# A change to a kernel

A Trainium2 kernel in Tile. Each change is traced through the code before it is run; then its result is given, and at the end why.

## The inputs

From the reference program:

~~~python
D_MODEL = 2048
BATCH = 1
SEQ = 128
DEPTH = 1
DEC_BATCH = 1
DEC_SEQ = 512
PAST_LEN = 256
GRID_W = 64
HEAD_DIM = 128
ATTN_WIDTH = D_MODEL // 2
NA_HEADS = ATTN_WIDTH // HEAD_DIM
POOL_WIDTH = D_MODEL - ATTN_WIDTH
POOL_GROUPS = 4
POOL_GROUP_WIDTH = POOL_WIDTH // POOL_GROUPS
POOL_WINDOWS = (2, 4, 8, 16)
MIX_WIDTH = ATTN_WIDTH + POOL_WIDTH
IN_WIDTH = 3 * ATTN_WIDTH + POOL_WIDTH
WIN_R_MAX = 8
WIN_C = 16
STRIP_C = 2 * WIN_C
Q_BLOCK = 128
D_FF = ((8 * D_MODEL + 3 * 256 - 1) // (3 * 256)) * 256
EPS = 1e-6
NEG = -1e30
kernel_name = "hybrid_natten_poolmix_flow_step"
_drawn_inputs = setup_inputs
def setup_inputs(seed: int = 0) -> dict:
    key = jax.random.key(seed)
    ks = jax.random.split(key, 24)
    f32 = jnp.float32
    def nrm(k, shape, scale):
        return jax.random.normal(k, shape, f32) * scale
    def gain(k, shape):
        return 1.0 + 0.05 * jax.random.normal(k, shape, f32)
    return {
        "x_prompt": nrm(ks[0], (BATCH, SEQ, D_MODEL), 1.0),
        "x_sample": nrm(ks[1], (DEC_BATCH, DEC_SEQ, D_MODEL), 1.0),
        "cache_k": nrm(ks[2], (DEC_BATCH, DEPTH, PAST_LEN, NA_HEADS, HEAD_DIM), 1.0),
        "cache_v": nrm(ks[3], (DEC_BATCH, DEPTH, PAST_LEN, NA_HEADS, HEAD_DIM), 1.0),
        "c": nrm(ks[4], (DEC_BATCH, D_MODEL), 1.0),
        "c_ctx": nrm(ks[5], (D_MODEL,), 1.0),
        "w_ada": nrm(ks[6], (DEPTH, D_MODEL, 6 * D_MODEL), 0.5 * D_MODEL ** -0.5),
        "b_ada": nrm(ks[7], (DEPTH, 6 * D_MODEL), 0.02),
        "norm1_g": gain(ks[8], (DEPTH, D_MODEL)),
        "w_in": nrm(ks[9], (DEPTH, D_MODEL, IN_WIDTH), D_MODEL ** -0.5),
        "q_norm_g": gain(ks[10], (DEPTH, HEAD_DIM)),
        "k_norm_g": gain(ks[11], (DEPTH, HEAD_DIM)),
        "rpb": nrm(ks[12], (DEPTH, NA_HEADS, 2 * WIN_R_MAX - 1, 2 * WIN_C - 1), 0.1),
        "w_pool": nrm(ks[13], (DEPTH, POOL_GROUPS, POOL_GROUP_WIDTH, POOL_GROUP_WIDTH), POOL_GROUP_WIDTH ** -0.5),
        "pool_scale": gain(ks[14], (DEPTH, POOL_WIDTH)),
        "out_norm_attn_g": gain(ks[15], (DEPTH, ATTN_WIDTH)),
        "out_norm_pool_g": gain(ks[16], (DEPTH, POOL_WIDTH)),
        "w_out": nrm(ks[17], (DEPTH, MIX_WIDTH, D_MODEL), MIX_WIDTH ** -0.5),
        "norm2_g": gain(ks[18], (DEPTH, D_MODEL)),
        "w_gate": nrm(ks[19], (DEPTH, D_MODEL, D_FF), D_MODEL ** -0.5),
        "w_up": nrm(ks[20], (DEPTH, D_MODEL, D_FF), D_MODEL ** -0.5),
        "w_down": nrm(ks[21], (DEPTH, D_FF, D_MODEL), D_FF ** -0.5),
    }
def setup_inputs(seed=0):
    import zlib
    import numpy as np
    out = dict(_drawn_inputs(seed))
    spreads = {}
    factors = {'q_norm_g': 7.568,
     'rpb': 7.637,
     'pool_scale': 5.6,
     'out_norm_attn_g': 5.533,
     'out_norm_pool_g': 5.673,
     'norm2_g': 4.224}
    for name, (base, spread) in spreads.items():
        noise = np.random.default_rng([zlib.crc32(name.encode()), seed]).standard_normal(out[name].shape)
        drawn = base * np.exp(spread * noise) if base else spread * noise
        out[name] = __import__('jax').numpy.asarray(drawn.astype(out[name].dtype))
    for name, factor in factors.items():
        out[name] = (out[name] * factor).astype(out[name].dtype)
    return out
~~~

## The kernel

This version passes the check below. Parts that the changes do not touch are left out, as marked.

~~~python
from contextlib import ExitStack
from types import SimpleNamespace
import concourse.bass as bass
import concourse.tile as tile
from concourse import mybir
from concourse.masks import make_identity
from concourse._compat import with_exitstack
F32 = mybir.dt.float32
F32R = mybir.dt.float32r
BF16 = mybir.dt.bfloat16
AF = mybir.ActivationFunctionType
ALU = mybir.AluOpType
AX = mybir.AxisListType
ENG = mybir.EngineType
PSUM = bass.MemoryType.PSUM
P = 128
D = 2048
NKT = D // P
NKP = NKT // 2
NT = 5
TOK = NT * P
HB = TOK // 2
HX = HB + 2
SMP = 512
HEADS = 8
DH = 128
AW = 1024
FF = 5632
NPAIR = FF // 256
# ... lines 30 to 35 left out
RPB_H = 15 * 31
RPB_PAD = 16
RW = 265
# ... lines 39 to 42 left out
def tile_hybrid_step(
# ... lines 44 to 52 left out
    w_ada: bass.AP,
# ... lines 54 to 61 left out
    y_prompt: bass.AP,
    y_sample: bass.AP,
    new_k: bass.AP,
    new_v: bass.AP,
):
# ... lines 67 to 71 left out
    def token_ap(sample, prompt, t, c0, cn):
        if t == NT - 1:
            return dram_ap(prompt, c0, [[D, P], [1, cn]])
        return dram_ap(sample, t * 16 * D + c0, [[D, 16], [GRID_W * D, ROWS], [1, cn]])
# ... lines 76 to 80 left out
    const = ctx.enter_context(tc.tile_pool(name="const", bufs=1))
    dram = ctx.enter_context(tc.tile_pool(name="dram", bufs=1, space=bass.MemoryType.DRAM))
    cp = ctx.enter_context(tc.tile_pool(name="cp", bufs=1, side="right", reuse_waits="tile"))
# ... lines 84 to 86 left out
    def c_tile(i):
        return cp.tile([P, 2 * HX], F32, tag=f"c{i}", name=f"c{i}", bufs=1)
    def quarters(tiles, w):
        return [t[:, h * w : h * w + w] for t in tiles for h in range(2)]
# ... lines 91 to 93 left out
    x2_s = dram.tile([NKT, P, TOK], F32, name="x2_s")
    c_s = dram.tile([P, NKT, 32], F32, name="c_s")
    x_s = dram.tile([NKT, P, TOK], F32, name="x_s")
    h2_s = dram.tile([NKT, P, TOK], F32, name="h2_s")
    yh_s = dram.tile([NPAIR, P, 7, HB], F32, name="yh_s")
    yl_s = dram.tile([NPAIR, P, 7, HB], F32, name="yl_s")
# ... lines 100 to 107 left out
    c4 = wp.tile([P, NKT, 32], F32, name="c4")
    nc.vector.memset(c4, 0.0)
    for s, v in ((0, V_C), (1, V_CC)):
        nc.scalar.activation(c4[:, :, s], vec[:, v : v + NKT], AF.Silu)
    nc.sync.dma_start(c_s, c4)
    gs = {1: const.tile([P, NKT, 2], F32, name="gs1"), 2: const.tile([P, NKT, 2], F32, name="gs2")}
    sh = {1: const.tile([P, NKT, 2], F32, name="sh1"), 2: const.tile([P, NKT, 2], F32, name="sh2")}
    gate_c = {2: const.tile([P, NKT, 2], F32, name="g1c"), 5: const.tile([P, NKT, 2], F32, name="g2c")}
    gk = const.tile([P, 2], F32, name="gk")
    nc.vector.tensor_scalar(gk[:, 0:1], vec[:, V_QG : V_QG + 1], DH**-0.5, None, op0=ALU.mult)
    nc.vector.tensor_tensor(gk[:, 1:2], gk[:, 0:1], vec[:, V_KG : V_KG + 1], op=ALU.mult)
    def rstd(out, ss, n, width):
        nc.vector.tensor_scalar(out, ss, 1.0 / width, EPS, op0=ALU.mult, op1=ALU.add)
        nc.gpsimd.tensor_tensor(out, out, nhalf[:, :n], op=ALU.pow)
    def load_k(w, k0, nk, c0, cn, raw):
        nc.sync.dma_start(
            raw.rearrange("p (k n) -> p k n", k=nk),
            w[k0 * P : (k0 + nk) * P, c0 : c0 + cn].rearrange("(k p) n -> p k n", p=P),
        )
        return raw
    def split(raw):
        hi = wp.tile([P, 512], F32R, tag="whi", name="whi", bufs=4)
        lo = wp.tile([P, 512], F32R, tag="wlo", name="wlo", bufs=4)
        nc.scalar.copy(hi, raw)
        nc.gpsimd.tensor_tensor(lo, raw, hi.bitcast(F32), op=ALU.subtract)
        return hi, lo
    def mm3(out, xhi, xlo, whi, wlo, first, last):
        mm(out, lhsT=xhi, rhs=whi, start=first, stop=False)
        mm(out, lhsT=xhi, rhs=wlo, start=False, stop=False)
        mm(out, lhsT=xlo, rhs=whi, start=False, stop=last)
    def finish_mod(which, k0, n, scale, shift, sh_vec, sc_vec):
        v_n = V_N1 if which == 1 else V_N2
        if scale is not None:
            bsc = vec[:, V_BADA + sc_vec * NKT + k0 :][:, :n].unsqueeze(2).broadcast_to([P, n, 2])
            gain = vec[:, v_n + k0 :][:, :n].unsqueeze(2).broadcast_to([P, n, 2])
            dst = gs[which][:, k0 : k0 + n, :]
            nc.vector.tensor_tensor(dst, scale, bsc, op=ALU.add)
            nc.vector.scalar_tensor_tensor(dst, dst, 1.0, gain, op0=ALU.add, op1=ALU.mult)
        if shift is not None:
            bsh = vec[:, V_BADA + sh_vec * NKT + k0 :][:, :n].unsqueeze(2).broadcast_to([P, n, 2])
            nc.vector.tensor_tensor(sh[which][:, k0 : k0 + n, :], shift, bsh, op=ALU.add)
    h_hi = [hp.tile([P, TOK], F32R, name=f"hhi{k}") for k in range(NKT)]
    h_lo = [hp.tile([P, TOK], F32R, name=f"hlo{k}") for k in range(NKT)]
    sp_cm, sp = pool("start")
    pp_cm, pp = pool("start_ps", space=PSUM)
    vacc = [[vc.tile([P, 512], F32, name=f"v{t}{vb}") for vb in range(2)] for t in range(NT)]
# ... lines 154 to 162 stand in the diff
                    w_ada[k * P : (k + nk) * P, c0 : c0 + m].rearrange("(k p) n -> p k n", p=P),
                )
            for kt in range(k, k + nk):
                j = kt % 4
                mm(
                    acc[32 * j : 32 * j + 32, 0 : 2 * m],
                    lhsT=c4[:, kt, :],
                    rhs=raw[:, kt - k, :],
                    start=kt < 4,
                    stop=kt >= NKT - 4,
                    tile_position=(0, 32 * j),
                )
            yield
        au = c_tile(2 + flip)
        nc.scalar.copy(au[:, 0 : 2 * m], acc[:, 0 : 2 * m])
        yield
        tr = pp.tile([P, 512], F32, tag="ada", name="tr", bufs=2)
        for q in range(2 * n):
            nc.tensor.transpose(tr[:, q * P : (q + 1) * P], au[:, q * P : (q + 1) * P], ident)
        red = sp.tile([P, 4, 2], F32, tag="red", name="red", bufs=2)
        nc.vector.tensor_reduce(
            red[:, 0 : 2 * n, :],
            tr[:, 0 : 2 * m].rearrange("p (c j s) -> p c s j", c=2 * n, j=4)[:, :, 0:2, :],
            axis=AX.X,
            op=ALU.add,
        )
        finish_mod(1, k0, n, red[:, 0:n, :], red[:, n : 2 * n, :], 0, 1)
    def turn(kt):
        ps_s = pp.tile([P, 512], F32, tag="tp", name="ps_s")
        ps_p = pp.tile([P, P], F32, tag="tq", name="ps_p")
        for t in range(4):
            nc.tensor.transpose(ps_s[:, t * P : (t + 1) * P], xn[t][:, kt * P : (kt + 1) * P], ident)
        nc.tensor.transpose(ps_p, xn[4][:, kt * P : (kt + 1) * P], ident)
        h = c_tile(kt % 2)[:, 0:TOK]
        hi, lo = h_hi[kt], h_lo[kt]
        for src, s, sl in ((ps_s, 0, slice(0, SMP)), (ps_p, 1, slice(SMP, TOK))):
            g, b = gs[1][:, kt, s : s + 1], sh[1][:, kt, s : s + 1]
            nc.scalar.activation(hi[:, sl], src, AF.Identity, bias=b, scale=g)
            nc.vector.tensor_scalar(h[:, sl], src, g, b, op0=ALU.mult, op1=ALU.add)
        nc.gpsimd.tensor_tensor(lo, h, hi.bitcast(F32), op=ALU.subtract)
    starts = [(0, 1), (1, 1)] + [(k, 2) for k in range(2, NKT, 2)]
    done = [0]
    def ada_stream():
        for b, block in enumerate(starts):
            yield from ada_start(*block, b % 2)
            done[0] = b + 1
    stream = ada_stream()
    def ada_until(b):
        while done[0] < b:
            next(stream, None)
    xn = []
    for t in range(NT):
        xn.append(sp.tile([P, D], F32, name=f"x{t}"))
        nc.sync.dma_start(xn[t], token_ap(x_sample, x_prompt, t, 0, D))
    ada_until(1)
    ss1 = sp.tile([P, NT], F32, name="ss1")
    rs1 = sp.tile([P, NT], F32, name="rs1")
    for t, xt in enumerate(xn):
        junk = wp.tile([P, 1024], F32, tag="raw", name="junk", bufs=3).bitcast(BF16)
        nc.scalar.activation(junk, xt, AF.Square, accum_out=ss1[:, t : t + 1])
        rstd(rs1[:, t : t + 1], ss1[:, t : t + 1], 1, D)
        nc.vector.tensor_scalar(xt, xt, rs1[:, t : t + 1], None, op0=ALU.mult)
    def store_v(vb):
        col = slice(vb * 512, vb * 512 + 512)
        for t in range(NT):
            nc.sync.dma_start(v_s[t * P : (t + 1) * P, col], vacc[t][vb])
# ... lines 229 to 235 stand in the diff
    IN_BLOCKS = [(3 * AW + 256 * i, 2 * HEADS + 2 * i) for i in range(4)]
    for i in range(4):
        IN_BLOCKS += [(256 * i, 2 * i), (AW + 256 * i, HEADS + 2 * i)]
    OUT_K = (4, 5, 6, 7, 0, 1, 2, 3)
    steps = [pair_of(w_in, i, c0) for c0, _ in IN_BLOCKS for i in range(NKP)]
    steps += [pair_of(w_out, i, j * 256) for j in range(8) for i in OUT_K]
    steps += [pair_of(w, i, q * 256) for q in range(NPAIR) for w in (w_gate, w_up) for i in range(NKP)]
    steps += [pair_of(w_down, p, j * 256) for p0, p1 in GROUPS for j in range(8) for p in range(p0, p1)]
    raws, xs = {}, {}
    fetched, summed = set(), set()
    def places(f, a, b):
        v = f[:, a, :]
        part, inner = list(v.ap)
        stride = f[:, 1, :].offset - f[:, 0, :].offset
        return bass.AP(tensor=v.tensor, offset=v.offset, ap=[part, [(b - a) * stride, 2], inner])
    def fetch(s):
        if s < len(steps) and s not in fetched:
            fetched.add(s)
            raws[s] = f = gu.tile([P, 8, P], F32, tag="wf", name="wf", bufs=3)
            nc.sync.dma_start(f[:, 4:8, :].rearrange("p s n -> p (s n)").rearrange("p (k n) -> p k n", k=2), steps[s])
    def sums(s, eng=nc.gpsimd):
        if s < len(steps) and s not in summed:
            summed.add(s)
            f = raws[s]
            tt = lambda o, a, b, op: eng.tensor_tensor(o, a, b, op=op)
            tt(f[:, 0, :], f[:, 7, :], f[:, 5, :], ALU.add)
            tt(f[:, 1, :], f[:, 0, :], f[:, 6, :], ALU.subtract)
            tt(f[:, 2:4, :], places(f, 6, 4), places(f, 7, 1), ALU.subtract)
    def x_hi(s):
        if s in raws and s not in xs:
            hi = gu.tile([P, 7, P], F32R, tag="xhi", name="xhi", bufs=3)
            lo = gu.tile([P, 7, P], F32R, tag="xlo", name="xlo", bufs=3)
            nc.scalar.copy(hi, raws[s][:, 0:7, :])
            xs[s] = hi, lo
    def x_lo(s, eng=nc.vector):
        if s in raws:
            f, (hi, lo) = raws.pop(s), xs[s]
            eng.tensor_tensor(lo, f[:, 0:7, :], hi.bitcast(F32), op=ALU.subtract)
# ... lines 274 to 279 left out
    def y_sum(y, i, eng):
        if y[0] is None:
            s_next[0] += 1
            y[0] = sum_pools[s_next[0] % len(sum_pools)].tile(list(y[1].shape), F32, tag="S", name="S", bufs=1)
        s, g = y
        tt = lambda o, a, b: eng.tensor_tensor(o, a, b, op=ALU.subtract)
# ... lines 286 to 291 left out
    def split_given(y, op, hi=True, lo=True, eng=nc.vector):
        _, g = y
        if hi:
            nc.scalar.copy(op[0][:, 4:7, :], g[:, 0:3, :])
        if lo:
            eng.tensor_tensor(op[1][:, 4:7, :], g[:, 0:3, :], op[0][:, 4:7, :].bitcast(F32), op=ALU.subtract)
    def split_sums(y, op, hi=True, lo=True, eng=nc.vector, part=slice(0, 4)):
        s, _ = y
        if hi:
            nc.scalar.copy(op[0][:, 0:4, :], s)
        if lo:
            eng.tensor_tensor(op[1][:, part, :], s[:, part, :], op[0][:, part, :].bitcast(F32), op=ALU.subtract)
# ... lines 304 to 306 left out
    def at(s, fn, *args):
        jobs.setdefault(s, []).append((fn, args))
    now = [0]
    def banks(w, n=7):
        return [psum.tile([P, HX], F32, tag="p", name="pp", bufs=7)[:, 0:w] for _ in range(n)]
    def products(ps, x, y, first, last, order):
        for n in order:
            b, (i, j) = ps[n], PRODUCTS[n]
            mm(b, lhsT=x[0][:, i, :], rhs=y[j][0], start=first, stop=False)
            mm(b, lhsT=x[0][:, i, :], rhs=y[j][1], start=False, stop=False)
            mm(b, lhsT=x[1][:, i, :], rhs=y[j][0], start=False, stop=last)
    def combine(ps, c):
        p1, p6, p5, p7, p3, p4, p2 = ps
        add = lambda o, a, b: nc.vector.tensor_tensor(o, a, b, op=ALU.add)
        nc.scalar.copy(c[0], p1)
        add(c[3], c[0], p6)
        add(c[1], c[3], p5)
        add(c[2], c[3], p7)
        add(c[3], c[2], p5)
        add(c[1], c[1], p3)
        add(c[2], c[2], p4)
        add(c[0], c[0], p2)
    def step(ps, y, first, out, order=range(7)):
        s = now[0]
        now[0] = s + 1
# ... lines 332 to 335 left out
        for fn, args in jobs.pop((s, 0), ()):
            fn(*args)
        products(ps, xs.pop(s), y, first, out is not None, order)
# ... lines 339 to 341 left out
        for fn, args in jobs.pop((s, 1), ()):
# ... lines 343 to 346 left out
    plan, makers, held = [], {}, {}
    E = {"DVE": nc.vector, "Pool": nc.gpsimd}
# ... lines 349 to 352 left out
    def op(eng, dur, key, fn, after=(), uses=(), lat=0.0):
# ... lines 354 to 362 left out
    def issue(begin=None, window=0.25):
# ... lines 364 to 366 left out
        while plan:
            ready = []
            for o in plan:
# ... lines 370 to 381 left out
                _, t, eng = min(
# ... lines 383 to 386 left out
            first = min(r[0] for r in ready)
            t, o, wanted, eng, dur = min((r for r in ready if r[0] <= first + window), key=lambda r: r[1].key)
# ... lines 389 to 400 left out
    def dma(key, kb, pairs, after=(), uses=()):
# ... lines 402 to 406 left out
    def on(names, key, n, fn, after=(), uses=(), copy=False):
# ... lines 408 to 412 left out
    def copy_to(e, out, src, scale=None):
# ... lines 414 to 457 left out
    def take(key, g, s, after=()):
        got = op("none", 0.0, key, lambda: None, (*taken, *after), (g,))
        taken[:] = [op("none", 0.0, key, lambda: None, (got,), (s,))]
        return got
# ... lines 462 to 468 left out
    def plan_split(key, y, g, s, w, get, given, summed):
        hi_g = on("ACT", key, 3 * w, lambda e: split_given(y(), get(), lo=False), given, (g,))
        lo_g = on("DVE Pool", key, 3 * w, lambda e: split_given(y(), get(), hi=False, eng=E[e]), (hi_g,), (g,))
        hi_s = on("ACT", key, 4 * w, lambda e: split_sums(y(), get(), lo=False), summed, (s, g))
        out = [lo_g]
        for part in (slice(0, 2), slice(2, 4)):
            out.append(
                on(
# ... lines 477 to 479 left out
                    lambda e, part=part: split_sums(y(), get(), hi=False, eng=E[e], part=part),
# ... lines 481 to 486 left out
    def plan_h(i, key):
        g, s = place("f"), place("f")
        y = lambda: (four(s, HB), four(g, HB))
        def join(e, j):
            d = g.tile[:, 2 * j * HB : 2 * j * HB + TOK]
            kt = 2 * i + j
            E[e].tensor_tensor(d, h_hi[kt].bitcast(F32), h_lo[kt].bitcast(F32), op=ALU.add)
        got = take(key, g, s)
        joined = [on("DVE Pool", key, TOK, lambda e, j=j: join(e, j), (got,), (g,)) for j in range(2)]
        summed = plan_y_sums(key, y, g, s, HB, joined)
        def hi(e):
            t_tiles[i] = [tl.tile([P, 3, HB], F32R, name=f"t{n}{i}") for n in ("hi", "lo")]
            nc.scalar.copy(h_hi[2 * i + 1][:, HB:TOK], four(s, HB)[:, 0, :])
            nc.scalar.copy(t_tiles[i][0], four(s, HB)[:, 1:4, :])
        def lo(e, part):
            if part == 0:
# ... lines 503 to 506 left out
        his = on("ACT", key, 4 * HB, hi, summed, (s,))
        return [
            on("DVE Pool", key, n, lambda e, part=part: lo(e, part), (his,), (s,)) for part, n in ((0, HB), (1, 3 * HB))
        ]
    def h_operand(i):
        out = []
        for h, t in zip((h_hi, h_lo), t_tiles[i]):
            even, odd = h[2 * i], h[2 * i + 1]
            out.append([odd[:, HB:TOK], t[:, 0, :], t[:, 1, :], t[:, 2, :], even[:, 0:HB], even[:, HB:TOK], odd[:, 0:HB]])
        return list(zip(*out))
    turn(0)
    for b, (k0, n) in enumerate(starts):
        more = b + 1 < len(starts)
        if not more:
            close(sp_cm)
            gu = ctx.enter_context(tc.tile_pool(name="gu", bufs=1, side="right", reuse_waits="tile"))
# ... lines 523 to 526 left out
        for vb in range(2):
            raw = load_k(w_in, k0, n, 2 * AW + vb * 512, 512, wp.tile([P, 1024], F32, tag="raw", name="raw", bufs=3)[:, 0 : n * 512])
            ws = [split(raw[:, i * 512 : i * 512 + 512]) for i in range(n)]
            for t in range(NT):
# ... lines 531 to 537 left out
                else:
                    nc.vector.tensor_tensor(dst, ps, dst, op=ALU.add)
                if b:
                    next(stream, None)
# ... lines 542 to 553 left out
    ps_cm, psum = pool("in_ps", space=PSUM)
    def ada_end(v, n, tr, red):
        nc.vector.tensor_reduce(
            red, tr.rearrange("p (c j s) -> p c s j", c=4, j=4)[:, :, 0:2, :], axis=AX.X, op=ALU.add
        )
        if v == 4:
            finish_mod(2, 4 * n, 4, red, None, 3, 4)
        elif v == 3:
            finish_mod(2, 4 * n, 4, None, red, 3, 4)
# ... lines 563 to 609 stand in the diff
    def drain(gen):
        for _ in gen:
            pass
    ADA = [(2, n) for n in range(4)] + [(4, n) for n in range(4)] + [(3, n) for n in range(4)]
    ADA_IN = 8
    def store_in(c, tile0):
        for i in range(2):
            nc.sync.dma_start(p_s[tile0 + i], c[i][:, 0:TOK])
    kind("f", 4, lambda i: fp.tile([P, 4 * HB], F32, tag=f"f{i}", name=f"f{i}", bufs=1))
    ready = [plan_h(i, 2.83 * i - 8) for i in range(NKP)]
    fetch(3)
    plan_first()
    group = plan_steps(NKP, 0.0, HB, h_operand, lambda i: ready[i], EARLY_FIRST)
    issue(window=0.1)
    for b, (_, tile0) in enumerate(IN_BLOCKS):
        c = [c_tile(2 * (b % 2) + n) for n in range(2)]
        if b == 0:
# ... lines 627 to 639 stand in the diff
            drain(ada)
            close(ad_cm)
            f_cm, fpl = pool("fa", side="right")
            early_cm, early = pool("early", side="right")
    close(tl_cm)
    close(hp_cm)
    close(ps_cm)
    hopA = ctx.enter_context(tc.tile_pool(name="hopA", bufs=1, reuse_waits="tile"))
    ssa = hopA.tile([P, NT, HEADS], F32, name="ssa")
    small = hopA.tile([P, 64], F32, name="small")
    def slot_tile(i, part, dtype):
        hop = hopA if i < 4 else hopB
        return hop.tile([P, 7 * HX], dtype, tag=f"{part}{i}", name=f"y{part}{i}", bufs=1)
    def slot(i, w):
        return [slot_tile(i, n, F32R)[:, 0 : 7 * w].rearrange("p (s n) -> p s n", s=7) for n in ("hi", "lo")]
    att_cm, att = pool("att")
    ps_cm, psum = pool("att_ps", space=PSUM)
    LEAD = 10.0
    att_kinds = set()
    def sb_kind(name, shape, n):
        att_kinds.add(name)
        kind(name, n, lambda i: att.tile(shape, F32, tag=f"{name}{i}", name=f"{name}{i}", bufs=1), LEAD)
    for name, shape, n in (
# ... lines 663 to 675 left out
        ("at", [P, NT, DH], 2),
# ... lines 677 to 679 left out
        ("red", [P, 4, 2], 2),
    ):
        sb_kind(name, shape, n)
    kind("f", 3, lambda i: fpl.tile([P, 4 * HX], F32, tag=f"f{i}", name=f"f{i}", bufs=1))
    for name in ("q", "k"):
        held[name][0] = 0.0
        makers[name] = lambda i, name=name: (att if i else early).tile(
            [P, TOK], F32, tag=f"{name}{i}", name=f"{name}{i}", bufs=1
        )
    for name, n in (("s", 2), ("tp", 2), ("o", 1), ("x", 3), ("y", 0)):
        att_kinds.add(name)
        kind(name, n, lambda i, name=name: psum.tile([P, 512], F32, tag=f"{name}{i}", name=name, bufs=1), LEAD)
    cmask = att.tile([P, 4, 256], F32, name="cmask")
    kgb = att.tile([P, DH], F32, name="kgb")
    def act(key, n, fn, after=(), uses=()):
        return on("ACT", key, n, lambda e: fn(), after, uses)
    def dve(key, n, fn, after=(), uses=()):
        return on("DVE", key, n, lambda e: fn(), after, uses)
    def affine(out, ss, width):
        nc.vector.tensor_scalar(out, ss, 1.0 / width, EPS, op0=ALU.mult, op1=ALU.add)
    def power(out, n):
        nc.gpsimd.tensor_tensor(out, out, nhalf[:, :n], op=ALU.pow)
    def rows_of(cols, diag, eng=nc.vector):
        eng.tensor_tensor(
# ... lines 704 to 706 left out
            op=ALU.mult,
# ... lines 708 to 712 left out
    UNIT = 3.4
# ... lines 714 to 719 left out
    def plan_head(h):
        hc = slice(h * DH, (h + 1) * DH)
        key = UNIT * (NT * h - 4)
        b = SimpleNamespace(**{n: place(n) for n in ("q", "k", "ck", "rt", "v", "ckT", "diag", "kn", "kp", "at", "aT", "r")})
        early = key - UNIT * 6
        k_in = dma(early, 330, lambda: [(b.k.tile, p_s[HEADS + h])], (), (b.k,))
        q_in = dma(early, 330, lambda: [(b.q.tile, p_s[h])], (), (b.q,))
        first = RPB_PAD + h * RPB_H + 7 * 31 + 15 - 16 + RW - 1
        rt_in = dma(
            early, 136, lambda: [(b.rt.tile, dram_ap(rpb, rpb.shape[0] - 1 - first, [[1, 16], [31, 8], [1, RW]]))], (), (b.rt,)
        )
        ck_in = dma(early, 131, lambda: [(b.ck.tile, cache_k[:, hc].rearrange("(c p) d -> p c d", p=P))], (), (b.ck,))
# ... lines 732 to 744 left out
        for n, (src, src_in) in enumerate(((b.k, k_in), (b.q, q_in))):
# ... lines 746 to 768 left out
        for c0, c1 in CUTS:
# ... lines 770 to 816 left out
        for t in range(NT):
# ... lines 818 to 823 left out
            if t < 4:
                def bias(e, t=t, bm=bm):
# ... lines 826 to 863 left out
            ex = act(
                key,
                n + 180,
                lambda s=s, pr=pr, st=st, n=n, rq=rq: nc.scalar.activation(
# ... lines 868 to 870 left out
                    bias=st.tile[:, 0:1],
                    scale=rq(),
# ... lines 873 to 920 left out
        for c0, c1 in CUTS:
# ... lines 922 to 939 left out
    zt = [slot_tile(3, "hi", F32), slot_tile(3, "lo", F32), slot_tile(2, "hi", F32)]
    z = [zt[e // 3][:, e % 3 * TOK : (e % 3 + 1) * TOK] for e in range(8)]
    sqs = zt[2][:, 2 * TOK : 3 * TOK]
    sqz = slot_tile(2, "lo", F32)
    work = [[slot_tile(i, n, F32) for n in ("hi", "lo")] for i in range(2)]
    kind("wk", 2, lambda i: work[i], LEAD)
    SH = EXT + EXP
    def plan_features(e, key):
# ... lines 948 to 953 left out
        loaded = dma(
# ... lines 955 to 973 left out
        def edges(name):
            eng = E[name]
# ... lines 976 to 983 left out
        for m in range(1, g + 2):
            halo = sum(2 ** (l - 2) for l in range(m + 1, g + 2))
            back, fore = (1, 0) if m == 1 else (2 ** (m - 2), 2 ** (m - 2))
            for c0, cn, unit, base, o0 in ((8, GRID_W, ROWS, 0, 0), (8, P, 1, EXT, SMP)):
                lo, hi = base + (c0 - halo) * unit, base + (c0 + cn + halo) * unit
# ... lines 989 to 998 left out
    def plan_pooling(key, step):
        added = None
        z_done, all_mm = {}, []
        for g in range(4):
# ... lines 1003 to 1005 left out
            for et in range(2):
                e = 2 * g + et
                scale = vec[:, V_PS + e : V_PS + e + 1]
# ... lines 1009 to 1056 left out
    def plan_row(key, ss_of, out_cols, diag, bank, after, uses, n=AW):
# ... lines 1058 to 1062 left out
        for c0, c1 in CUTS:
# ... lines 1064 to 1080 left out
    def once(make):
        got = []
# ... lines 1083 to 1087 left out
    def plan_operands(key, added, z_done, all_mm):
# ... lines 1089 to 1094 left out
        def scale(i, j, f):
# ... lines 1096 to 1099 left out
        scaled, pairs = {}, []
        for i in range(4):
            g, s = place("f"), place("f")
            y = lambda g=g, s=s: (four(s, HB), four(g, HB))
            got = take(key + i, g, s, rows)
# ... lines 1105 to 1120 left out
    def plan_attention_row(key):
        ss = small[:, 32 : 32 + NT]
        total = dve(key, 60, lambda: nc.vector.tensor_reduce(ss, ssa, axis=AX.X, op=ALU.add), added_up)
        diag = once(lambda: c_tile(0)[:, 0:TOK])
        return plan_row(key, lambda: ss, r_att, diag, "x", (total,), ())
    def plan_attention_operands(key, switch, hold, rows):
        out = []
        for i in range(4):
# ... lines 1129 to 1131 left out
            got = take(k - 8, g, s, added_up[-1:])
            loaded = dma(
# ... lines 1134 to 1136 left out
                (got, *a_stored[2 * i : 2 * i + 2]),
                (g,),
            )
            def scale(e, j, g=g):
                d = g.tile[:, 2 * j * HB : 2 * j * HB + TOK]
                E[e].tensor_tensor(d, d, hold.row, op=ALU.mult)
            scaled = [on("DVE Pool", k, TOK, lambda e, j=j, f=scale: f(e, j), (loaded, *rows), (g,)) for j in range(2)]
# ... lines 1144 to 1150 left out
    kind("xi", 1, lambda i: c_tile(1)[:, 0:512])
    kind("xo", 1, lambda i: c_tile(3)[:, 0:512], LEAD + 9)
    def plan_x(t, n, key, bank="x", after=()):
        xi, xo, x = place("xi"), place("xo"), place(bank)
        loaded = dma(key - 6, 262, lambda: [(xi.tile, token_ap(x_sample, x_prompt, t, n * 512, 512))], after, (xi,))
# ... lines 1156 to 1158 left out
        turned = op("PE", 4 * TURN, key, turn_x, (loaded,), (xi, x))
# ... lines 1160 to 1179 left out
    def one_bank(n=512):
        return psum.tile([P, 512], F32, tag="x", name="x", bufs=1)[:, 0:n]
    def to_output():
        nonlocal hopB, psum
# ... lines 1184 to 1187 left out
        ff_cm, psum = pool("ff_ps", space=PSUM)
# ... lines 1189 to 1192 left out
    kind("b", 1, lambda i: one_bank())
# ... lines 1194 to 1200 left out
    c = [c_tile(q) for q in range(2)]
    combine(group.ps, quarters(c, HB))
# ... lines 1203 to 1209 left out
    def x2_add(j, c, q):
        kt = 2 * j + q
        for s, sl in ((0, slice(0, SMP)), (1, slice(SMP, TOK))):
            nc.vector.scalar_tensor_tensor(
                c[q][:, sl], c[q][:, sl], gate_c[2][:, kt, s : s + 1], xo.xT[:, q, sl], op0=ALU.mult, op1=ALU.add
            )
    def x2_block(j, c):
        for q in range(2):
            x2_add(j, c, q)
            nc.sync.dma_start(x2_s[2 * j + q], c[q][:, 0:TOK])
        for q in range(2):
            if j == 0 and q == 0:
                xo.sumsq = c_tile(2)[:, 0:TOK]
                nc.scalar.activation(xo.sumsq, c[q][:, 0:TOK], AF.Square)
            else:
                nc.scalar.activation(xo.xT[:, q, :], c[q][:, 0:TOK], AF.Square)
                nc.gpsimd.tensor_tensor(xo.sumsq, xo.sumsq, xo.xT[:, q, :], op=ALU.add)
    def h2_block(j, c):
        for q in range(2):
            kt = 2 * j + q
            for s, sl in ((0, slice(0, SMP)), (1, slice(SMP, TOK))):
                nc.scalar.activation(c[q][:, sl], c[q][:, sl], AF.Copy, scale=gs[2][:, kt, s : s + 1])
            nc.sync.dma_start(h2_s[kt], c[q][:, 0:TOK])
    x_load(0)
# ... lines 1234 to 1240 stand in the diff
            c = [c_tile(q) for q in range(2)] if n == NKP - 1 else None
            step(ps, both(yslot[n]), n == 0, c and quarters(c, HB))
            if j == 1 and n == 2:
                x2_block(0, cs0)
            if j == 1 and n == 4:
# ... lines 1246 to 1252 stand in the diff
    drain(ada)
    for fn, args in jobs.pop((now[0], 0)):
        fn(*args)
    r_col = small[:, 15:20]
    h2_op = {}
    def plan_h2(i, key, stored, clear):
        g, s = place("f"), place("f")
        y = lambda: (four(s, HX), four(g, HX))
        from_x2 = i >= 6
        def load():
            out = []
            for j in range(2):
                src = (x2_s if from_x2 else h2_s)[2 * i + j].rearrange("p (h n) -> p h n", h=2)
                out.append((four(g, HX)[:, 2 * j : 2 * j + 2, 0:HB], src))
            return out
        def scale(e, j):
            kt = 2 * i + j
            for h, c0, c1, s in ((0, 0, HB, 0), (1, 0, SMP - HB, 0), (1, SMP - HB, HB, 1)):
                part = four(g, HX)[:, 2 * j + h, c0:c1]
                copy_to(e, part, part, gs[2][:, kt, s : s + 1])
        def shift(e):
            cols = sh[2][:, 2 * i : 2 * i + 2, :].rearrange("p k s -> p (k s)")
            copy_to(e, four(g, HX)[:, :, HB:HX], cols.unsqueeze(2).broadcast_to([P, 4, 2]))
        got = take(key - 6, g, s)
        loaded = dma(key - 6, 660, load, (got, *stored), (g,))
        scaled = [loaded, on("ACT DVE", key - 6, 20, shift, (got,), (g,), True)]
        if from_x2:
            scaled += [on("ACT DVE", key, TOK + 400, lambda e, j=j: scale(e, j), (loaded,), (g,), True) for j in range(2)]
        summed = plan_y_sums(key, y, g, s, HX, scaled)
        def get():
            if i not in h2_op:
                h2_op[i] = slot(i, HX)
            return h2_op[i]
        return plan_split(key, y, g, s, HX, get, (*scaled, clear), (*summed, clear))
    kind("f", 3, lambda i: fpl.tile([P, 4 * HX], F32, tag=f"f{i}", name=f"f{i}", bufs=1))
    kind("b", 1, lambda i: one_bank())
# ... lines 1289 to 1292 left out
    def combine7():
        hold7.c = [c_tile(q) for q in range(2)]
        combine(last_w.ps, quarters(hold7.c, HB))
    comb = op("DVE", 2.9, T_BLK, combine7, (last_w.ops[-1],))
    stored, squared = [], []
    for q in range(2):
        added = dve(T_BLK, TOK, lambda q=q: x2_add(7, hold7.c, q), (comb, x_got))
        stored.append(dma(T_BLK, 330, lambda q=q: [(x2_s[14 + q], hold7.c[q][:, 0:TOK])], (added,)))
        sq = on("ACT Pool", T_BLK, TOK, lambda e, q=q: square(e, xo.xT[:, q, :], hold7.c[q][:, 0:TOK]), (added,))
        squared.append(
            on(
# ... lines 1304 to 1306 left out
                lambda e, q=q: E[e].tensor_tensor(xo.sumsq, xo.sumsq, xo.xT[:, q, :], op=ALU.add),
# ... lines 1308 to 1313 left out
    h2_first, rows_used[:] = None, []
    hold_rho, rho_done = plan_row(
        T_BLK + 8, lambda: st()[:, :, 0], r_col, lambda: xo.xT[:, 0, :], "b", (norm_sums,), (b0,), D
    )
    h2_ready = []
    for i in range(NKP):
        h2_ready.append(plan_h2(i, T_BLK + 2.83 * i - 16, stored if i == 7 else (), last_w.ops[i]))
    WEIGHT.update(DVE=0.7, ACT=0.3)
# ... lines 1322 to 1333 stand in the diff
            return [(0, HB, cols[q])]
        return [(0, SMP - HB, cols[q - 1]), (SMP - HB, HB, cols[q])]
    def scale_rho(t):
        for tile_ in t:
            v = tile_.rearrange("p (h n) -> p h n", h=2)[:, :, 0:HB]
            nc.vector.tensor_tensor(v, v, xo.rho.rearrange("p (h n) -> p h n", h=2), op=ALU.mult)
    def gate(t, part):
        for q, cq in list(enumerate(quarters(t, HX)))[2 * part : 2 * part + 2]:
            for c0, c1, b in halves(t, q):
                nc.scalar.activation(cq[:, c0:c1], cq[:, c0:c1], AF.Silu, bias=b)
    def pair_view(t):
        return t.rearrange("p (h n) -> p h n", h=2)[:, :, 0:HB]
    def f_sums(sg, c):
        g = [q[:, 0:HB] for q in quarters(c, HX)]
        t = [q[:, 0:HB] for q in quarters(sg, HX)]
# ... lines 1349 to 1351 left out
        sub(t[2], g[1], g[3])
        sub(t[3], g[0], t[1])
    def f_split(pair, first, blocks):
        yh = rhop.tile([P, 4, HB], F32R, tag="yh", name="yh", bufs=1)
        n = 0
        for v in blocks:
            w = v.shape[1]
            hi = yh[:, n : n + w, :]
# ... lines 1360 to 1371 stand in the diff
        f_split(pair, 4, [pair_view(c[0]), pair_view(c[1])[:, 0:1, :]])
    ready, loading = {}, {}
    def y_load(p, part):
        if part == 0:
            loading[p] = slot(p % YB, HB)
            ready[p] = both(loading[p])
        to, src = loading[p][part // 2], (yh_s, yl_s)[part // 2]
        c0, c1 = ((0, 4), (4, 7))[part % 2]
# ... lines 1380 to 1388 stand in the diff
            if pair == 0 and up == 1:
                close(xt_cm)
                close(f_cm)
                rho_cm, rhop = pool("rho")
                rho = rhop.tile([P, TOK], F32, name="rho")
# ... lines 1394 to 1400 stand in the diff
                c = [c_tile(q) for q in range(2)]
                combine(first_ff.ps, quarters(c, HX))
            else:
                ps = banks(HX)
                for n in range(NKP):
# ... lines 1406 to 1418 stand in the diff
                at((now[0], 1), gate, sg, 0)
                at((now[0] + 1, 1), gate, sg, 1)
        if pair == NPAIR - 2:
            drain(ada_gen)
            ada_gen = None
    acc = []
# ... lines 1425 to 1449 stand in the diff
        else:
            tr = psum.tile([P, HX], F32, tag="p", name="ytr", bufs=7)[:, 0 : 256 * len(js)]
        for q in range(2 * len(js)):
            src = acc[2 * js[q // 2] + q % 2][:, t * P : (t + 1) * P]
            nc.tensor.transpose(tr[:, q * P : (q + 1) * P], src, ident)
        return tr
    rooms = [0]
# ... lines 1457 to 1468 stand in the diff
            tr = turn_y((j,), t, "p", 7)
            if t % 2:
                nc.scalar.copy(r3[:, t, :], tr)
            else:
                nc.vector.tensor_copy(r3[:, t, :], tr)
            nc.sync.dma_start(token_ap(y_sample, y_prompt, t, j * 256, 256), r3[:, t, :])
    for gi, (p0, p1) in enumerate(GROUPS):
        n = p1 - p0
        base = now[0]
        last_group = gi == len(GROUPS) - 1
# ... lines 1479 to 1516 stand in the diff
def _constants():
    import numpy as np
    order = np.array([r * GRID_W + c for c in range(GRID_W) for r in range(ROWS)])
    mask = np.full((P, 4, 256), -1e30, np.float32)
    for cb in range(4):
        cols = np.repeat(np.arange(32) + KEY_COL[cb], ROWS)
        for jj in range(16):
            st = min(max(cb * 16 + jj - WIN_C // 2, 0), GRID_W - WIN_C)
# ... lines 1525 to 1529 left out
    for g, w in enumerate(POOL_WINDOWS):
# ... lines 1531 to 1533 left out
def kernel(**inputs):
# ... lines 1535 to 1545 left out
    given = [
        ("x_prompt", i["x_prompt"].reshape(P, D)),
        ("x_sample", i["x_sample"].reshape(SMP, D)),
# ... lines 1549 to 1553 left out
        ("w_ada", i["w_ada"][0]),
# ... lines 1555 to 1565 left out
    for name, a in given:
        a = np.ascontiguousarray(a)
        arrays[f"in_{name}_dram"] = a
        args.append(nc.dram_tensor(f"in_{name}_dram", a.shape, mybir.dt.from_np(a.dtype), kind="ExternalInput").ap())
    flat = [(P, D), (SMP, D), (P, AW), (P, AW)]
    for k, (shape, dtype) in enumerate(_OUTS):
        args.append(nc.dram_tensor(f"out_{k}_dram", flat[k], mybir.dt.from_np(np.dtype(dtype)), kind="ExternalOutput").ap())
# ... lines 1573 to 1575 left out
    return tuple(r.results[0][f"out_{k}_dram"].reshape(shape) for k, (shape, _) in enumerate(_OUTS))
~~~

## The check

Each version is built for the chip and then run in the instruction-level simulator with its race detector on. The run must end, and the outputs must be finite and agree with the reference within bounds. A version can fail by a data race, a semaphore race, a deadlock, NaN or inf, wrong values, a read of memory that it has not written, or a refusal by the build. The simulator fills memory that was never written with NaN and refuses most reads of bytes that still belong to an earlier tile. Tile gives a tile its slot at its first write; tiles of one tag take their slots in the order in which the code first writes them, while other ready work may be reordered; a deadlock over slots is found when the kernel is built. The race detector takes semaphore waits and drains, with what follows from them, as order. Queue order serves between TensorE's matmuls and transposes, except in the row-tile case below; on another engine it does not order a compute instruction's write after an earlier compute instruction's read, whatever the distance. It also counts as data races, when nothing orders them, two engines on one PSUM bank and 32-partition quadrant, reads included; two matmuls from different row tiles of one tiling mode into one bank and quadrant; and two Pool instructions in which different Q7 cores both read or both write the same 16 partitions, the cores being counted from each operand's start partition. A wait on an engine's compute instruction covers its earlier compute instructions. Most reads of SBUF or PSUM bytes last written under another tensor's name are refused, padding included.

## Change 1, to the kernel above

~~~diff
--- before.py
+++ after.py
@@ -154,9 +154,10 @@
     def ada_start(k0, n, flip):
         m = n * P
         acc = pp.tile([P, 512], F32, tag="ada", name="acc", bufs=2)
-        nk = 4 // n
+        nk = 4
         for k in range(0, NKT, nk):
-            raw = sp.tile([P, nk, 2 * m], F32, tag="araw", name="araw", bufs=5)
+            raw = sp.tile([P, 8 * 2 * P], F32, tag="araw", name="araw", bufs=3)[:, 0 : nk * 2 * m]
+            raw = raw.rearrange("p (k n) -> p k n", k=nk)
             for half, c0 in ((0, D + k0 * P), (1, k0 * P)):
                 nc.sync.dma_start(
                     raw[:, :, half * m : half * m + m],
@@ -229,7 +230,7 @@
         nc.sync.dma_start(new_v[:, col], vacc[4][vb])
     PRODUCTS = ((6, 6), (1, 1), (0, 0), (2, 2), (3, 5), (5, 3), (4, 4))
     EARLY_FIRST = (0, 4, 6, 1, 2, 3, 5)
-    GROUPS = ((0, 4), (4, 8), (8, 13), (13, 18), (18, 22))
+    GROUPS = ((0, 3), (3, 7), (7, 12), (12, 17), (17, 22))
     YB = 7
     def pair_of(w, i, c0):
         return w[2 * i * P : (2 * i + 2) * P, c0 : c0 + 256].rearrange("(k p) n -> p k n", p=P)
@@ -563,47 +564,57 @@
         else:
             bias = vec[:, V_BADA + v * NKT + 4 * n :][:, :4].unsqueeze(2).broadcast_to([P, 4, 2])
             nc.vector.tensor_tensor(gate_c[v][:, 4 * n : 4 * n + 4, :], red, bias, op=ALU.add)
-    def ada_stream2(units, apool, nk, bank, shared=None, bufs=4):
-        flat = [(u, k) for u in range(len(units)) for k in range(0, NKT, nk)]
+    def ada_stream2(units, rooms, nset, rest, bank, red_pool, red_bufs):
+        flat = [(u, k) for u in range(len(units)) for k in range(0, NKT, 4)]
         loaded = {}
         def load(a):
             if a < len(flat):
                 (v, n), k = units[flat[a][0]], flat[a][1]
-                raw = shared(a % bufs)[:, 0 : nk * 512] if shared else apool.tile([P, nk * 512], F32, tag="araw", name="araw", bufs=bufs)
-                loaded[a] = load_k(w_ada, k, nk, v * D + n * 512, 512, raw)
-        rest = shared(bufs) if shared else apool.tile([P, 1024], F32, name="rest")
+                loaded[a] = got = rooms(a % nset)
+                c0 = v * D + n * 512
+                if isinstance(got, list):
+                    for i, r in enumerate(got):
+                        nc.sync.dma_start(r, w_ada[(k + i) * P : (k + i + 1) * P, c0 : c0 + 512])
+                else:
+                    load_k(w_ada, k, 4, c0, 512, got)
+                    loaded[a] = [got[:, i * 512 : i * 512 + 512] for i in range(4)]
         c4 = rest[:, 0:512].rearrange("p (k s) -> p k s", k=NKT)
         sb = rest[:, 512:1024]
         nc.sync.dma_start(c4, c_s)
-        for a in range(bufs - 1):
+        for a in range(nset):
             load(a)
-        yield
+        yield False
         for a, (u, k) in enumerate(flat):
             v, n = units[u]
             if k == 0:
                 acc = bank()
-            load(a + bufs - 1)
             raw = loaded.pop(a)
-            for i in range(nk):
-                kt = k + i
-                j = kt % 4
+            for i in range(4):
                 mm(
-                    acc[32 * j : 32 * j + 32, :],
-                    lhsT=c4[:, kt, :],
-                    rhs=raw[:, i * 512 : i * 512 + 512],
-                    start=kt < 4,
-                    stop=kt >= NKT - 4,
-                    tile_position=(0, 32 * j),
+                    acc[32 * i : 32 * i + 32, :],
+                    lhsT=c4[:, k + i, :],
+                    rhs=raw[i],
+                    start=k == 0,
+                    stop=k == NKT - 4,
+                    tile_position=(0, 32 * i),
                 )
-            if k == NKT - nk:
+            load(a + nset)
+            if k == NKT - 4:
                 nc.scalar.copy(sb, acc)
-                yield
+                yield True
                 tr = bank()
                 for q in range(4):
                     nc.tensor.transpose(tr[:, q * P : (q + 1) * P], sb[:, q * P : (q + 1) * P], ident)
-                red = hopA.tile([P, 4, 2], F32, tag="red2", name="red2", bufs=1) if shared else apool.tile([P, 4, 2], F32, tag="red2", name="red2", bufs=2)
+                red = red_pool.tile([P, 4, 2], F32, tag="red2", name="red2", bufs=red_bufs)
                 ada_end(v, n, tr, red)
-            yield
+            yield False
+    def ada_pool(units, apool, nset, bank):
+        rooms = lambda i: apool.tile([P, 2048], F32, tag="araw", name="araw", bufs=nset)
+        return ada_stream2(units, rooms, nset, apool.tile([P, 1024], F32, name="rest"), bank, apool, 2)
+    def run_at(gen, due):
+        if due or asked[0]:
+            asked[0] = next(gen, None)
+    asked = [False]
     def run(gen, n=1):
         for _ in range(n):
             next(gen, None)
@@ -627,13 +638,13 @@
             combine(group.ps, quarters(c, HB))
             close(fp_cm)
             ad_cm, ad = pool("ada", side="right")
-            ada = ada_stream2(ADA[:ADA_IN], ad, 2, lambda: psum.tile([P, 512], F32, tag="x", name="x", bufs=1))
+            ada = ada_pool(ADA[:ADA_IN], ad, 2, lambda: psum.tile([P, 512], F32, tag="x", name="x", bufs=1))
         else:
             ps = banks(HB)
             for i in range(NKP):
                 step(ps, h_operand(i), i == 0, quarters(c, HB) if i == NKP - 1 else None)
                 if b > 1 or i > 2:
-                    run(ada)
+                    run_at(ada, i % 2 == 0)
         if b < len(IN_BLOCKS) - 1:
             at((now[0], 0), store_in, c, tile0)
         if b == len(IN_BLOCKS) - 2:
@@ -1234,7 +1245,8 @@
     fa_tile = lambda i: fpl.tile([P, 4 * HX], F32, tag=f"f{i}", name=f"f{i}", bufs=1)
     fa = [fa_tile(i) for i in range(3)]
     ada_rooms = [fa[i][:, h * 512 : h * 512 + 512] for i in range(2) for h in range(2)] + fa[2:]
-    ada = ada_stream2(ADA[8:], None, 1, one_bank, lambda i: ada_rooms[i], 4)
+    ada = ada_stream2(ADA[8:], lambda i: ada_rooms[0:4], 1, ada_rooms[4], one_bank, hopA, 1)
+    run(ada)
     for j in range(1, 7):
         ps = banks(HB)
         for n in range(NKP):
@@ -1246,7 +1258,7 @@
                 h2_block(0, cs0)
             if n == 3:
                 x_load(j)
-            run(ada, 1 + n % 2)
+            run_at(ada, n % 2 == 0)
         at((now[0], 0), x2_block, j, c)
         if j < 6:
             at((now[0] + 2, 0), h2_block, j, c)
@@ -1322,12 +1334,13 @@
     first_ff = plan_steps(NKP, T_BLK, HX, lambda i: both(h2_op[i]), lambda i: h2_ready[i], EARLY_FIRST, (comb,))
     issue(window=0.1)
     xo.rho = hold_rho.row
+    def add_shift(t):
+        for q, cq in enumerate(quarters(t, HX)):
+            for c0, c1, b in halves(t, q):
+                nc.scalar.activation(cq[:, c0:c1], cq[:, c0:c1], AF.Identity, bias=b)
     def times(t, sg):
-        for q, (cq, bq) in enumerate(zip(quarters(t, HX), quarters(sg, HX))):
-            for c0, c1, b in halves(t, q):
-                nc.vector.scalar_tensor_tensor(
-                    cq[:, c0:c1], cq[:, c0:c1], b, bq[:, c0:c1], op0=ALU.add, op1=ALU.mult
-                )
+        for a, b in zip(t, sg):
+            nc.vector.tensor_tensor(pair_view(a), pair_view(a), pair_view(b), op=ALU.mult)
     def halves(t, q):
         cols = [c[:, HB : HB + 1] for c in quarters(t, HX)]
         if q % 2 == 0:
@@ -1360,12 +1373,14 @@
             nc.scalar.copy(hi, v)
             nc.vector.tensor_tensor(v, v, hi.bitcast(F32), op=ALU.subtract)
             n += w
-        nc.sync.dma_start(yh_s[pair][:, first : first + n, :], yh[:, 0:n, :].bitcast(F32))
-        n = first
-        for v in blocks:
-            w = v.shape[1]
-            nc.sync.dma_start(yl_s[pair][:, n : n + w, :], v)
-            n += w
+        def store():
+            nc.sync.dma_start(yh_s[pair][:, first : first + n, :], yh[:, 0:n, :].bitcast(F32))
+            m = first
+            for v in blocks:
+                w = v.shape[1]
+                nc.sync.dma_start(yl_s[pair][:, m : m + w, :], v)
+                m += w
+        at((now[0], 1), store)
     def split_f_sums(sg, pair):
         f_split(pair, 0, [pair_view(t) for t in sg])
     def split_f_given(c, pair):
@@ -1380,9 +1395,10 @@
         nc.sync.dma_start(to[:, c0:c1, :].bitcast(F32), src[p][:, c0:c1, :])
     f0 = now[0] - NKP
     last_up = f0 + 8 * (2 * NPAIR - 1)
-    for p in range(GROUPS[0][1]):
-        for part in range(4):
-            at((last_up + p, 1), y_load, p, part)
+    def late_loads(first, pairs):
+        for i, (p, part) in enumerate((p, part) for p in pairs for part in range(4)):
+            at((first + 1 + 2 * i // 3, 1), y_load, p, part)
+    late_loads(last_up, range(GROUPS[0][1]))
     ada_gen = None
     for pair in range(NPAIR):
         for up in range(2):
@@ -1394,7 +1410,7 @@
                 nc.scalar.copy(rho, xo.rho)
                 xo.rho = rho
                 ad_cm, ad = pool("ada3", side="right")
-                ada_gen = ada_stream2([(5, n) for n in range(4)], ad, 1, one_bank)
+                ada_gen = ada_pool([(5, n) for n in range(4)], ad, 1, one_bank)
             if pair == NPAIR - 1 and up == 0:
                 close(ad_cm)
             if pair + up == 0:
@@ -1406,13 +1422,14 @@
                     c = [c_tile(2 * up + q) for q in range(2)] if n == NKP - 1 else None
                     step(ps, both(h2_op[n]), n == 0, c and quarters(c, HX))
                     if ada_gen is not None:
-                        run(ada_gen)
+                        run_at(ada_gen, n % 4 == 0)
             if up:
                 at((now[0], 0), scale_rho, c)
+                at((now[0], 1), add_shift, c)
                 at((now[0] + 1, 0), times, c, sg)
                 at((now[0] + 2, 0), f_sums, sg, c)
                 at((now[0] + 3, 0), split_f_sums, sg, pair)
-                at((now[0] + 5, 0), split_f_given, c, pair)
+                at((now[0] + 6, 0), split_f_given, c, pair)
             else:
                 sg = c
                 at((now[0], 0), scale_rho, sg)
@@ -1425,25 +1442,17 @@
     for n in ("hi", "lo"):
         y = slot_tile(7, n, F32)
         acc += [y[:, q * TOK : (q + 1) * TOK] for q in range(3)]
-    def accumulate(gi, j, c):
+    def start_sum(j):
+        for kt in (2 * j, 2 * j + 1):
+            nc.sync.dma_start(acc[kt], x2_s[kt])
+    def accumulate(j, c):
         for q in range(2):
             kt = 2 * j + q
             for s, sl in ((0, slice(0, SMP)), (1, slice(SMP, TOK))):
-                g = gate_c[5][:, kt, s : s + 1]
                 a = acc[kt][:, sl]
-                if gi == 0:
-                    nc.scalar.activation(a, a, AF.Copy, scale=g)
-                else:
-                    nc.vector.scalar_tensor_tensor(a, c[q][:, sl], g, a, op0=ALU.mult, op1=ALU.add)
-    x2_in = {}
-    def load_x2(j):
-        x2_in[j] = t = slot_tile(1, ("hi", "lo")[j % 2], F32)[:, 0 : 2 * TOK].rearrange("p (k n) -> p k n", k=2)
-        for q in range(2):
-            nc.sync.dma_start(t[:, q, :], x2_s[2 * j + q])
-    def add_x2(j):
-        t = x2_in.pop(j)
-        for q, eng in ((0, nc.vector), (1, nc.gpsimd if j < 7 else nc.vector)):
-            eng.tensor_tensor(acc[2 * j + q], acc[2 * j + q], t[:, q, :], op=ALU.add)
+                nc.vector.scalar_tensor_tensor(
+                    a, c[q][:, sl], gate_c[5][:, kt, s : s + 1], a, op0=ALU.mult, op1=ALU.add
+                )
     def turn_y(js, t, tag, bufs):
         if tag == "x":
             tr = one_bank(256 * len(js))
@@ -1457,12 +1466,13 @@
     def room():
         rooms[0] += 1
         i = rooms[0] % 4
-        return slot_tile(2 + i // 2, ("hi", "lo")[i % 2], F32)[:, 0 : 4 * HB]
+        free = [n for n in range(YB) if n not in [p % YB for p in range(*GROUPS[-1])]]
+        return slot_tile(free[i // 2], ("hi", "lo")[i % 2], F32)[:, 0 : 4 * HB]
     def finish(j, t):
         tr = turn_y((j, j + 1), t, "x", 1)
         yt = room()[:, 0:512]
         nc.scalar.copy(yt, tr)
-        nc.sync.dma_start(token_ap(y_sample, y_prompt, t, j * 256, 512), yt)
+        nc.scalar.dma_start(token_ap(y_sample, y_prompt, t, j * 256, 512), yt)
     def finish_end(j):
         r3 = room().rearrange("p (t n) -> p t n", t=NT)
         for t in range(NT):
@@ -1479,38 +1489,43 @@
         if not last_group:
             q0, q1 = GROUPS[gi + 1]
             early = YB - n
-            for q in range(q1 - q0):
+            for q in range(min(early, q1 - q0)):
                 for part in range(4):
-                    s = base + 1 + 2 * (4 * q + part) if q < early else base + 7 * n + q - early
-                    at((s, 1), y_load, q0 + q, part)
+                    at((base + 1 + 2 * (4 * q + part) * n // 5, 1), y_load, q0 + q, part)
+            late_loads(base + 7 * n, range(q0 + early, q1))
         for j in range(8):
-            if gi == 0 and j == 2:
+            if gi == 0 and j == 3:
                 close(rho_cm)
                 dn_cm, dn = pool("dn")
                 for i in range(8):
                     acc.append(dn.tile([P, TOK], F32, name=f"acc{i}"))
-            if gi == 0 and j == 5:
-                acc += [c_tile(i)[:, 0:TOK] for i in range(2)]
-            if last_group:
-                load_x2(j)
+                for i in (3, 4):
+                    at((now[0], 1), start_sum, i)
+            if gi == 0 and j == 0:
+                for i in (0, 1):
+                    at((now[0], 1), start_sum, i)
+            if gi == 0 and j == 2:
+                at((now[0], 1), start_sum, 2)
+            if gi == 0 and j > 3:
+                if j == 5:
+                    acc += [c_tile(i)[:, 0:TOK] for i in range(2)]
+                if j + 1 < 8:
+                    at((now[0], 1), start_sum, j + 1)
             spare = [one_bank(HB)] if (gi * 8 + j) % 2 and not last_group else []
             ps = spare + banks(HB, 7 - len(spare))
             for p in range(p0, p1):
                 if p == p1 - 1:
-                    c = acc[2 * j : 2 * j + 2] if gi == 0 else [c_tile(2 + q)[:, 0:TOK] for q in range(2)]
+                    c = acc[4:6] if gi == 0 and j < 2 else [c_tile(2 + q)[:, 0:TOK] for q in range(2)]
                     step(ps, ready[p], p == p0, quarters(c, HB))
                 else:
                     step(ps, ready[p], p == p0, None)
             if not last_group or j < 7:
-                at((now[0], 0), accumulate, gi, j, c)
-                if last_group:
-                    at((now[0], 0), add_x2, j)
+                at((now[0], 0), accumulate, j, c)
             if last_group and j % 2 and j < 7:
                 for t in range(NT):
-                    at((now[0] + 1 + t, 1), finish, j - 1, t)
+                    at((now[0] + 2 + t, 1), finish, j - 1, t)
     finish_end(6)
-    accumulate(gi, 7, c)
-    add_x2(7)
+    accumulate(7, c)
     finish_end(7)
     close(dn_cm)
 _OUTS = [((1, 128, 2048), "float32"), ((1, 512, 2048), "float32"), ((1, 1, 128, 8, 128), "float32"), ((1, 1, 128, 8, 128), "float32")]
~~~

### Trace

1. The diff in order.
- `ada_start`: `nk = 4`; "araw" becomes `[P, 2048]` with 3 buffers.
- `GROUPS` becomes (0,3),(3,7),(7,12),(12,17),(17,22), which also reorders the w_down part of `steps`.
- `ada_stream2` is rewritten: `rooms`, `nset`, `rest`, loads after matmuls, yields carrying True or False; `ada_pool`, `run_at`, `asked` are new.
- Three call sites: pool "ada", the fa tiles, pool "ada3".
- `add_shift` on ScalarE is new; `times` becomes `tensor_tensor`.
- `f_split` stores are deferred into a job; `split_f_given` moves from +5 to +6.
- `late_loads` replaces the late part of the old y_load schedule; the early loads keep their own loop, with a new step formula.
- `start_sum` preloads x2 into `acc`; `load_x2`/`add_x2` go.
- `room` uses `free` slots; `finish` stores through `nc.scalar` and starts one step later.

2. `ada_start` shapes. For n=1, m=128: slice 4*2*128=1024, rearranged to [P,4,256]. For n=2: 2048, [P,4,512]. `rhs=raw[:, kt - k, :]` has width 2m, the width of `acc[..., 0 : 2*m]`. Column tile j=kt%4 owns its own quadrant, and `start=kt < 4` clears only that quadrant. Each block now has 4+1 yields, so the stream only runs further ahead; flip still alternates c2/c3.

3. Space while "start" is open. Per partition: h_hi/h_lo 32*2560=81920; vacc 10*2048=20480; c tiles 4*2576=10304; wp raw/whi/wlo/c4 12288+8192+8192+2048=30720; x tiles 40960; araw 24576 (20480 before). The sum is 208960, against about 208 KiB = 212992 by the Trainium skill's SBUF page. About 4032 bytes remain. Visible const tiles: gs, sh and gate_c 768, ident 512 (name seen, shape inferred), gk 8, vec near 750 if it holds the named vectors. Small start tiles are about 100. That fits by over 1 KiB, but the remaining allocations are in omitted lines, so this stays a residual risk and not a finding.

4. `ada_stream2`, first use: 8 units give 32 flat entries. Tiles are [P,2048]*2 = 16 KiB, equal to the old 4*4 KiB. The prologue loads a=0,1. At a=0 the matmuls read tile 0, then `load(a + nset)` allocates a=2, reusing tile 0. Could the load hang? Its slot's readers are already written before it, so the release exists. At a=31, load(33) fails `a < len(flat)` and does nothing. `raw[i]` is a 512-wide slice in both branches.

5. Bank use in the stream. `acc = bank()` at k==0, 16 matmuls, `nc.scalar.copy(sb, acc)`, `yield True`, then `tr = bank()` on the same one-buffer tag. All acc accesses precede tr's first write; its release needs only the copy. i equals kt%4 since k is a multiple of 4, so each quadrant sees start at k=0 and stop at k=12. Is `asked` dangerous when left True? It only causes an early `next`, and an exhausted generator returns None. All three streams are drained before their results' later phases.

6. Second use: `rooms` returns `ada_rooms[0:4]`, four 512-column views of fa[0], fa[1], and `ada_rooms[4]` is fa[2] (1288 columns, needs 1024). Four separate DMAs fill them, and a=1 is loaded after a=0's matmuls, so the overwrite follows the reads under Tile's tracking. Third use: one 8 KiB tile, equal to 4*2 KiB before; 4 units need 21 yields and `drain(ada_gen)` comes at pair NPAIR-2, before `close(ad_cm)`.

7. `add_shift`: `halves` gives (0,320) for even q, (0,192) and (192,320) for odd q. Bias columns sit at HB=320, outside what is written. ACT Identity with a per-partition bias is legal. Order: scale_rho (s,0), add_shift (s,1), times (s+1,0); sg's gates ran about 7 steps earlier. `pair_view` covers both halves of 320, so the product is the same (u+b)*silu.

8. Deferred store. In `step`, `now[0] = s + 1` precedes the jobs, so `at((now[0], 1), store)` falls in step s+1 phase 1. split_f_sums at +3 stores at +4; split_f_given at +6 takes the one-buffer yh after that store and stores at +7. The last pair: base+7 phase 1. `close(rho_cm)` is at group 0 j=3, base+9. c2/c3 are next taken by combine at j=2's last step, base+8. Both come after.

9. y loads. Group 0: i=0..11 at last_up+1+2i//3; pair 0 at +1, after h2_op[0]'s last read at +0; pair 2 part 3 at +8 = base, used at base+2. Next, pairs 3..6 finish at base+19, needed from base+24. Group 1 (base1, n=4): pairs 7,8,9 take slots 0..2, finished by group 0; pair 10 takes slot 3 at base1+29, after its read at base1+28; pair 11 takes slot 4 from base1+31 to base2+1, used at base2+4.

10. Group 2: pairs 14,15,16 take slots 0,1,2 from base2+36,+38,+41, after reads at +35,+36,+37. Pair 16's last part is at base2+43 = base3+3, used at base3+4; its `ready` is set at base3+1. Group 3 repeats this with 19,20,21 in slots 5,6,0. Every part is written before its matmul.

11. `start_sum`. j=0 loads kt 0..3 at base; combine for j=0 and j=1 goes to acc[4:6] as scratch, read by accumulate at (base+3,0) and (base+6,0). start_sum(2) overwrites acc[4:6] at (base+6,1), after that phase-0 read. start_sum(3),(4) at j=3 need indices 6..9: acc has 14 by then. start_sum(5) at j=4 uses 10,11; (6) at j=5 uses 12,13; (7) at j=6 uses 14,15, present since j=5. Each precedes its accumulate. c0/c1 were last read by the base+4 store.

12. The sum: x2 plus gate*c in every group, accumulate(7, c) done once at the end. No group loses its term.

13. Output. Last group's slots are 3,4,5,6,0, so `free` = [1,2]; their former pairs 15,16 ended in group 3. `finish` for j=5 runs at base4+32..36, inside 40 steps. The ACT-issued DMA after the ACT copy is a tracked dependency on its own queue.

14. No fault was followed to failure. The riskiest new access is start_sum(2) over the scratch acc[4:6], closed by accumulate(1) in phase 0 ahead of `at((now[0], 1), start_sum, 2)`. The tight start-phase space is the leftover doubt. The forecast is a pass.

Verdict before the run: it passes the check (chance of passing: 80 in 100).

### Result

The version passed the check. It also gave the right result on a Trainium2 chip.

## Why change 1 passed

A near version deadlocked:

~~~text
DeadlockException: Deadlock detected!
Tile c2_22197 (needed by I-22225, InstTensorCopy from kernel.py::322) is waiting for a slot of tag 'c2' (without tag= or offset=, a tile's tag is its name) of pool 'cp' (bufs=1); all of that tag's slots are held by c2_21942.
Tile pp_22241 (needed by I-22268, InstMatmult from kernel.py::316) is waiting for a slot of tag 'p' of pool 'ff_ps' (bufs=7); all of that tag's slots are held by pp_22115, pp_22116, pp_22117, pp_22118, pp_22119, pp_22120, pp_22240.
[cut]
~~~

From that version to this one:

~~~diff
--- before.py
+++ after.py
@@ -1505,6 +1505,6 @@
                 for i in (0, 1):
                     at((now[0], 1), start_sum, i)
-            if gi == 0 and j == 1:
-                at((now[0] + 1, 1), start_sum, 2)
+            if gi == 0 and j == 2:
+                at((now[0], 1), start_sum, 2)
             if gi == 0 and j > 3:
                 if j == 5:
@@ -1516,5 +1516,5 @@
             for p in range(p0, p1):
                 if p == p1 - 1:
-                    c = acc[4:6] if gi + j == 0 else [c_tile(2 + q)[:, 0:TOK] for q in range(2)]
+                    c = acc[4:6] if gi == 0 and j < 2 else [c_tile(2 + q)[:, 0:TOK] for q in range(2)]
                     step(ps, ready[p], p == p0, quarters(c, HB))
                 else:
~~~

The tightest place is who next takes tag `c2` after the last pair's up result. That tile is still read by `split_f_given`, now queued at `now[0] + 6`, and by its deferred `store` one step later: base+6 phase 0 and base+7 phase 1. With `GROUPS` starting at (0, 3), group 0's first three blocks combine at base+2, base+5 and base+8. `acc[4:6] if gi == 0 and j < 2` keeps the first two off `c_tile(2)` and `c_tile(3)`, so their first new write comes at base+8, after both late reads.

The near version used `acc[4:6]` only for `gi + j == 0`. Its j=1 combine took `c_tile(2)` at base+5, ahead of those reads. The message names that wait: a `c2` tile needed by an InstTensorCopy, likely `nc.scalar.copy(c[0], p1)`, while the older `c2` holds the only slot. The reads that would release it, one a ScalarE copy in `f_split`, likely stand behind it; the `pp` bank wait likely follows, since combine never empties its banks.

Moving `start_sum(2)` to j=2 phase 1 (base+6) lets accumulate(1) at (base+6, 0) read the scratch first. The rule, a slot given at first write in code order, comes from the stated check; it decides here together with the late reads, which likely stand behind that write on its engine.

The trace in hindsight. Step 8 decided it: it places the late store at base+7 and the next `c2`/`c3` write at base+8. Step 11 adds that both early combines use `acc[4:6]`, read at (base+3, 0) and (base+6, 0), before `start_sum(2)` overwrites it. Recounted, these agree with the code, as do the load steps in 9 and 10 and the sum 208960. Step 3 rested on left-out allocations and an assumed `ident` shape; the build that passed settles that the space suffices. Step 14 put the riskiest access at `start_sum(2)`; the near version broke instead on the `c2` slot that step 8 had closed.

To carry over. When a change defers reads of a one-buffer tile or shortens the steps before its tag is reused, count the step of the tag's next first write against the old tile's last read, deferred stores included.
